# A change to a kernel

A Trainium2 kernel in Tile. Each change is traced through the code before it is run; then its result is given, and at the end why.

## The inputs

From the reference program:

~~~python
D_MODEL = 1024
BATCH = 1
SEQ = 1024
DEPTH = 1
DEC_BATCH = 8
DEC_SEQ = 1
PAST_LEN = 2048
PAGE_SIZE = 128
WINDOW = 128
ATT_BLOCK = 128
HEAD_DIM = 64
N_Q_HEADS = 8
N_KV_HEADS = 2
GQA_GROUP = N_Q_HEADS // N_KV_HEADS
ATT_WIDTH = N_Q_HEADS * HEAD_DIM
KV_WIDTH = N_KV_HEADS * HEAD_DIM
N_BUCKETS = 32
MAX_DISTANCE = WINDOW
M_HEADS = 4
M_DV = (D_MODEL // 2) // M_HEADS
M_DK = M_DV // 2
M_WIDTH = M_HEADS * M_DV
M_QK_WIDTH = M_HEADS * M_DK
MLSTM_CHUNK = 64
D_FF = -(-8 * D_MODEL // (3 * 256)) * 256
N_IN = ATT_WIDTH + 2 * KV_WIDTH + 2 * M_QK_WIDTH + 2 * M_WIDTH + 2 * M_HEADS + 2 * D_MODEL
EPS = 1e-6
NEG = -1e30
kernel_name = 'hybrid_swa_sink_mlstm_decoder_step'
_drawn_inputs = setup_inputs
def setup_inputs(seed: int = 0) -> dict:
    key = jax.random.key(seed)
    ks = jax.random.split(key, 24)
    f32 = jnp.float32
    def nrm(k, shape, scale):
        return scale * jax.random.normal(k, shape, f32)
    win_buf = min(WINDOW, PAST_LEN)
    b_if = jnp.stack([nrm(ks[9], (DEPTH, M_HEADS), 0.1),
                      jnp.linspace(3.0, 6.0, M_HEADS)[None, :] + nrm(ks[10], (DEPTH, M_HEADS), 0.1)], axis=1)
    return {
        'x_prompt': nrm(ks[0], (BATCH, SEQ, D_MODEL), 1.0),
        'x_sample': nrm(ks[1], (DEC_BATCH, DEC_SEQ, D_MODEL), 1.0),
        'cache_k_win': nrm(ks[2], (DEPTH, DEC_BATCH, win_buf, N_KV_HEADS, HEAD_DIM), 1.0),
        'cache_v_win': nrm(ks[3], (DEPTH, DEC_BATCH, win_buf, N_KV_HEADS, HEAD_DIM), 1.0),
        'state_mlstm_C': nrm(ks[4], (DEPTH, DEC_BATCH, M_HEADS, M_DV, M_DK), 0.1),
        'state_mlstm_n': nrm(ks[5], (DEPTH, DEC_BATCH, M_HEADS, M_DK), 0.1),
        'state_mlstm_m': nrm(ks[6], (DEPTH, DEC_BATCH, M_HEADS), 1.0),
        'rel_bias': nrm(ks[7], (N_BUCKETS, N_Q_HEADS), 0.1),
        'w_in': nrm(ks[8], (DEPTH, D_MODEL, N_IN), D_MODEL ** -0.5),
        'b_if': b_if,
        'sinks': nrm(ks[11], (DEPTH, N_Q_HEADS), 0.5),
        'g_attn_norm': 1.0 + nrm(ks[12], (DEPTH, D_MODEL), 0.05),
        'g_head': 1.0 + nrm(ks[13], (DEPTH, M_WIDTH), 0.05),
        'w_att_out': nrm(ks[14], (DEPTH, ATT_WIDTH, D_MODEL), ATT_WIDTH ** -0.5),
        'w_mlstm_out': nrm(ks[15], (DEPTH, M_WIDTH, D_MODEL), M_WIDTH ** -0.5),
        'w_out': nrm(ks[16], (DEPTH, D_MODEL, D_MODEL), D_MODEL ** -0.5),
        'g_ffn_norm': 1.0 + nrm(ks[17], (DEPTH, D_MODEL), 0.05),
        'w_gate': nrm(ks[18], (DEPTH, D_MODEL, D_FF), D_MODEL ** -0.5),
        'w_up': nrm(ks[19], (DEPTH, D_MODEL, D_FF), D_MODEL ** -0.5),
        'w_down': nrm(ks[20], (DEPTH, D_FF, D_MODEL), D_FF ** -0.5),
        'g_final': 1.0 + nrm(ks[21], (D_MODEL,), 0.05),
    }
def setup_inputs(seed=0):
    import zlib
    import numpy as np
    out = dict(_drawn_inputs(seed))
    spreads = {}
    factors = {'rel_bias': 7.089, 'sinks': 8.0, 'g_head': 3.493}
    for name, (base, spread) in spreads.items():
        noise = np.random.default_rng([zlib.crc32(name.encode()), seed]).standard_normal(out[name].shape)
        drawn = base * np.exp(spread * noise) if base else spread * noise
        out[name] = __import__('jax').numpy.asarray(drawn.astype(out[name].dtype))
    for name, factor in factors.items():
        out[name] = (out[name] * factor).astype(out[name].dtype)
    return out
~~~

## The kernel

This version passes the check below. Parts that the changes do not touch are left out, as marked.

~~~python
import itertools
import math
from contextlib import ExitStack
import numpy as np
import concourse.bass as bass
import concourse.tile as tile
from concourse import mybir
from concourse._compat import with_exitstack
F32 = mybir.dt.float32
F32R = mybir.dt.float32r
BF16 = mybir.dt.bfloat16
AF = mybir.ActivationFunctionType
# ... lines 13 to 16 left out
P = 128
D = 1024
NP = 1024
NS = 8
NT = NP + NS
CW = 344
NCH = 3
CHUNKS = (0, 344), (344, 688), (688, 1032)
KD = D // P
NB = NP // P
DFF = 2816
# ... lines 28 to 34 stand in the diff
MS = (11, 2, 6)
AS = (6, 4, 2, 1, 2, 1)
ROWS = 8
PER_M = 4.85
Z_OFF = [0, 1, 2, 2, 3, 4, 0]
LAST = (4, 5)
# ... lines 41 to 48 stand in the diff
IN_ORDER = (ET.PE, ET.SP, ET.Pool)
C_Q, C_K, C_V, C_MQ, C_MK, C_MV, C_O, C_I, C_GA, C_GM = (
    0, 512, 640, 768, 1024, 1280, 1792, 2304, 2312, 3336)
def _bucket(dist):
    n = np.maximum(dist, 0)
    nf = np.maximum(n, 1).astype(np.float32)
    big = 16 + (np.log(nf / np.float32(16)) / np.float32(math.log(8.0)) * np.float32(16)).astype(np.int32)
    return np.where(n < 16, n, np.minimum(big, 31))
# ... lines 57 to 73 left out
def decoder_step(ctx, tc, x_prompt, x_sample, cache_k, cache_v, st_c, st_n, st_m, rel_bias, w_in, b_if, sinks,
# ... lines 75 to 84 left out
    wp = ctx.enter_context(tc.tile_pool(name="wp", bufs=2))
# ... lines 86 to 90 left out
    dp = ctx.enter_context(tc.tile_pool(name="dp", bufs=1, space=DRAM))
    def U(name, dt=F32, shape=None):
        return up.tile(shape or [P, NT], dt, tag="u", name=name)
    def T(name, shape, dt=F32):
        return tp.tile(shape, dt, tag="t", name=name)
    def S(name, shape, bufs=None):
        return mp.tile(shape, F32, tag="s_" + name, name=name, **({"bufs": bufs} if bufs else {}))
    def ps_g(name):
        return pg.tile([P, 512], F32, tag="g", name=name)
    def ps_a(name):
        return pa.tile([P, 512], F32, tag="a", name=name)
    def ps_t(name):
        return pt.tile([P, 512], F32, tag="t", name=name)
# ... lines 104 to 117 left out
    gbc = U("gbc", shape=[P, D])
# ... lines 119 to 125 left out
    def x_load(t):
        xt = U(f"x{t}", shape=[P, D])
        sp.dma_start(xt[0:rows[t], :], x_tok[t])
        xs.append(xt)
    class Slice:
# ... lines 131 to 134 left out
        own = False
        def load(self):
            self.st = U("ws_" + self.name, shape=[P, 8 * P]) if self.own else wp.tile([P, 8 * P], F32, tag="ws", name="ws_" + self.name)
            for dst, src in self.srcs:
                sp.dma_start(dst(self.view(self.st)), src)
        def parts(self):
            if self.own:
                return [U(n + self.name, F32R, [P, 8 * P]) for n in ("wh_", "wl_")]
            return [wp.tile([P, 8 * P], F32R, tag=n, name=n + "_" + self.name) for n in ("wh", "wl")]
        def split(self):
            hi, lo = self.parts()
            n = self.nk * self.width
            m = 1 if n < 1024 else 2
            for i in range(m):
                ns = slice(i * n // m, (i + 1) * n // m)
                split(hi[:, ns], lo[:, ns], self.st[:, ns])
            self.w = self.view(hi), self.view(lo)
    class KeptSlice(Slice):
        def split(self):
            Slice.split(self)
# ... lines 155 to 157 left out
    class AgainSlice:
        own = False
        def __init__(self, first, tags):
            self.first, self.tags, self.name = first, tags, first.name + "b"
        def load(self):
            pass
        def split(self):
            t = [wp.tile([P, 8 * P], F32R, tag=tag, name=f"w{'hl'[q]}_{self.name}") for q, tag in enumerate(self.tags)]
# ... lines 166 to 171 left out
    def gemm(ps, w, rhs, cs, tick=None):
# ... lines 173 to 180 left out
        for k in range(n):
            hh, hl = rhs[k]
            passes = [(w[1], hh), (w[0], hl), (w[0], hh)]
            for i, (a, b) in enumerate(passes):
# ... lines 185 to 187 left out
    def split(hi, lo, src):
        act.activation(hi, src, AF.Copy)
        tt(dve, lo, src, hi.bitcast(F32), ALU.subtract)
# ... lines 191 to 198 left out
    class GateSlice(Slice):
        def __init__(self):
            Slice.__init__(self, "if", KD, [(whole, wi[:, C_I:C_I + 8].rearrange("(k p) c -> p k c", p=P))], width=8)
        def split(self):
            big, hi = self.parts()
            pool.memset(big.bitcast(F32), 0.0)
            split(hi[:, 0:64], hi[:, 64:128], self.st[:, 0:64])
            big = big.rearrange("p (k c) -> p k c", c=P)
            for q in range(4):
                pool.tensor_copy(big[:, :, 32 * q:32 * q + 4],
                                hi[:, 64 * (q // 2):64 * (q // 2) + 64].rearrange("p (k c) -> p k c", c=8)[:, :, 4 * (q % 2):4 * (q % 2) + 4].bitcast(F32))
# ... lines 210 to 214 left out
    class Side:
# ... lines 216 to 218 left out
            self.gens.extend(g)
        def step(self, n):
            while n > 0 and self.gens:
                try:
                    next(self.gens[0])
                    n -= 1
                except StopIteration:
                    self.gens.pop(0)
# ... lines 227 to 232 stand in the diff
        n = len(nc.cur_bb.bb.instructions)
# ... lines 234 to 239 stand in the diff
    def start(tiles):
        sl = [p[0] for t in tiles for p in t.prods]
        queue = [w for w in sl if not w.own]
        for t in range(4):
            x_load(t)
            if t == 0:
                sp.dma_start(gbc, g_attn[0].partition_broadcast(P))
        for i in range(FIRST):
            sl[i].load()
            x_load(4 + i)
        x_load(8)
        loads, splits = queue[2:], queue[2:]
# ... lines 252 to 265 left out
        sl[0].split()
        norm_c(2, v2)
        sl[1].split()
        loads.pop(0).load()
        loads.pop(0).load()
        side.add(skewed([(t,) for t in range(3, NB + 1)], [norm_a, norm_b, norm_t, norm_c], [0, 1, 2, 3]), small_loads())
        return sl, loads, splits
    def run(tiles, jobs, sl, loads, splits):
        last = {}
# ... lines 275 to 280 stand in the diff
                started.add(t)
                if tile_.before:
                    tile_.before()
            if tile_.pre:
                tile_.pre(c)
            rate = tile_.per / sum(len(rhs) for _, rhs in tile_.prods)
            def tick():
                acc[0] += rate
                if acc[0] >= 1.0 - 1e-9:
                    acc[0] -= 1.0
                    side.step(1)
            pss = []
            for i, (w, rhs) in enumerate(tile_.prods):
                if tile_.mm:
                    ps = tile_.mm(w, tick)
                else:
# ... lines 297 to 307 stand in the diff
                sl[n + 2].split()
            if n + 1 == START and not mark:
                mark.append(len(nc.cur_bb.bb.instructions))
    def call(f, *a):
        f(*a)
        yield
    def rstd(v):
        dve.tensor_scalar(v, v, 1.0 / D, EPS, op0=ALU.mult, op1=ALU.add)
        tt(pool, v, v, nhalf[0:v.shape[0], 0:v.shape[1]], ALU.pow)
# ... lines 317 to 319 left out
    tiles, jobs = [], []
# ... lines 321 to 331 left out
    def norm_t(t, _=None):
# ... lines 333 to 335 left out
        for g in range(2):
            tps = (ps_t if t % 2 else ps_a)(f"xT{t}_{g}")
# ... lines 338 to 342 left out
    def norm_c(t, vs):
        ts_ = slice(t * P, t * P + rows[t])
        for g in range(2):
            split(hhw[g][:, :, ts_], hlw[g][:, :, ts_], vs[g])
    gcol = kp.tile([P, 12], F32, name="gcol")
    def gcol_job():
        gps = ps_t("gps")
# ... lines 350 to 368 left out
    def gate_rows():
# ... lines 370 to 411 left out
        for j in range(2):
            for u in range(2):
                pool.dma_start(decc[64 * u:64 * u + 64, j, :], d_dec[2 * j + u:2 * j + u + 1, :].to_broadcast([64, 8]))
        yield
        cols = kp.tile([P, NB, 4, 4], F32, name="cols")
        for g in range(2):
            ps = ps_t(f"mc{g}")
            for j in range(4):
# ... lines 420 to 426 stand in the diff
        act.copy(gs, ps3[0:NS, 0:8])
        yield d_bm, decc, cols, gs, d_int
    hm = [U(f"hm{j}") for j in range(4)]
    cst_c = [kp.tile([P, P + 1], F32, name=f"cst{j}") for j in range(2)]
    ahead = {}
    def mlstm_z(c):
        if c in ahead:
            return ahead.pop(c)
# ... lines 435 to 443 left out
    def mlstm_w(c, st):
# ... lines 445 to 447 left out
        main_line(tt, dve, bmb, bmb, maskT.unsqueeze(1).to_broadcast([P, 4, P]), ALU.add)
        for hd in range(4):
            act.activation(bmb[:, hd, :], bmb[:, hd, :], AF.Exp, bias=col[:, 0, hd:hd + 1])
        if c > 0:
            for j in range(2):
                main_line(tt, dve, kq[:, 2 + j, :], kq[:, 2 + j, :], mq[j][:, t0], ALU.mult)
        return bmb, kq, col
    def mlstm_a(c, st):
# ... lines 456 to 460 left out
        for u in range(2):
            o = 64 * u
            sps = ps_a(f"ms{c}_{u}")
# ... lines 464 to 466 left out
        vps = ps_t(f"mvt{c}")
# ... lines 468 to 470 left out
        kps = ps_t(f"mkt{c}")
# ... lines 472 to 476 left out
    def mlstm_b(c, st):
        bmb, va, kq, kw, col = st
        num = T(f"num{c}", [P, 2, 2, P + 1])
        for u in range(2):
            yps = ps_a(f"my{c}_{u}")
# ... lines 482 to 489 left out
    def mlstm_u(c, st):
        num, va, kw, col = st
        ps = ps_a(f"mu{c}")
# ... lines 493 to 520 left out
    def mlstm_d(c, num):
        t0 = slice(c * P, (c + 1) * P)
        hps = ps_t(f"mh{c}")
# ... lines 524 to 527 left out
    def mlstm_state_out():
        for j in range(2):
            ps = ps_t(f"co{j}")
# ... lines 531 to 535 left out
    def mlstm_sample():
# ... lines 537 to 539 left out
        ps1 = ps_t("sp1")
# ... lines 541 to 544 left out
        ps2 = ps_t("sp2")
# ... lines 546 to 551 left out
        dg = dp.tile([2, NS, 4], F32, name="dg")
# ... lines 553 to 555 left out
        for i in range(2):
            pool.dma_start(dg[i], rows_out[3][:, 4 * i:4 * i + 4])
# ... lines 558 to 562 left out
        for i in range(2):
            pool.dma_start(g[:, i:i + 1], rep(dg[i].rearrange("b (h o) -> (b h) o", o=1), 1))
# ... lines 565 to 568 left out
        cc = U("scc", shape=[P, 1024])
        cc2 = U("scc2", shape=[P, 1024])
        t1 = U("st1", shape=[P, 1024])
# ... lines 572 to 579 left out
        main_line(tt, dve, w[:, 0:1], g[:, 2:3], g[:, 1:2], ALU.add)
# ... lines 581 to 586 left out
        main_line(lambda: dve.tensor_scalar(k, k, w[:, 2:3], None, op0=ALU.mult))
# ... lines 588 to 592 left out
        for i in range(2):
            t3 = t1.rearrange("p (v d) -> p v d", d=64)
            c3 = cs[i].rearrange("p (v d) -> p v d", d=64)
            tt(dve, t3, v[:, 16 * i:16 * i + 16].unsqueeze(2).to_broadcast(b3), k.unsqueeze(1).to_broadcast(b3), ALU.mult)
            dve.scalar_tensor_tensor(out=cs[i], in0=cs[i], scalar=w[:, 0:1], in1=t1, op0=ALU.mult, op1=ALU.add)
            sp.dma_start(so[:, i * 1024:(i + 1) * 1024], cs[i])
            yield
            tt(dve, t3, c3, q.unsqueeze(1).to_broadcast(b3), ALU.mult)
            dve.tensor_reduce(num[:, 16 * i:16 * i + 16], t3, axis=AX.X, op=ALU.add)
# ... lines 602 to 613 left out
        ps = ps_t("sps")
# ... lines 615 to 624 left out
        ps4 = ps_t("sph")
# ... lines 626 to 632 left out
    biasp = [U(f"bias{kv}", shape=[P, 4, 256]) for kv in range(2)]
# ... lines 634 to 658 left out
    def bias_tables():
# ... lines 660 to 663 left out
        ps = ps_t("bt")
# ... lines 665 to 675 left out
        ps2 = ps_t("bts")
# ... lines 677 to 679 left out
    vtok = U("vtok", shape=[P, NB, P])
# ... lines 681 to 691 left out
    def v_tokens():
        for g in range(2):
            ps = ps_t(f"vt{g}")
# ... lines 695 to 699 left out
        ps = ps_a("kt")
# ... lines 701 to 705 left out
    def q_parts(i, bp):
        z = T(f"az{i}_{bp}", [P, 2, 256], F32R)
        for kv in range(2):
            hs, ls = (slice(64 * o, 64 * o + 64) for o in (kv, 1 - kv))
            q = qT[i][hs, 2 * bp * P:(2 * bp + 2) * P]
            act.activation(z[hs, kv], q, AF.Copy)
            tt(dve, z[ls, kv], q, z[hs, kv].bitcast(F32), ALU.subtract)
        zq[i, bp] = z
    def attn_a(i, bp):
        prs = [T(f"ap{i}_{bp}_{kv}", [P, 2, 256]) for kv in range(2)]
        z = zq.pop((i, bp))
        pr = lambda n, nk: prs[n // 2][:, n % 2, 0:nk]
        mx = S("amx", [P, 4], 3)
        nks = [P if 2 * bp + u == 0 else 2 * P for u in range(2)]
        spss = [ps_a(f"as{i}_{bp}_{kv}") for kv in range(2)]
        for u in range(2):
            for kv in range(2):
                b, nk = 2 * bp + u, nks[u]
                out = spss[kv][:, u * 256:u * 256 + nk]
                ks_ = slice((b + 1) * P - nk, (b + 1) * P)
                pe.matmul(out, z[:, kv, u * P:(u + 1) * P], ka[kv][:, ks_], start=True, stop=False)
                pe.matmul(out, z[:, kv, u * P:(u + 1) * P], kl[kv][:, ks_], start=False, stop=True)
        for kv in range(2):
            for u in range(2):
# ... lines 730 to 737 stand in the diff
        v2 = lambda t: t.rearrange("p (kv u) -> p kv u", u=2)
        dve.scalar_tensor_tensor(out=v2(nm), in0=v2(mx), scalar=-1.0, in1=hv(nsink), op0=ALU.mult, op1=ALU.min)
        sm = S("asm", [P, 4], 3)
        es = S("aes", [P, 4], 3)
        tt(dve, v2(es), hv(sink), v2(nm), ALU.add)
        act.activation(es, es, AF.Exp)
        for n in range(4):
            nk = nks[n % 2]
            act.activation(pr(n, nk), pr(n, nk), AF.Exp, bias=nm[:, n:n + 1], accum_out=sm[:, n:n + 1])
# ... lines 747 to 752 left out
    def attn_c(i, bp, st):
        prs, nks = st
        pTs = []
        for u in range(2):
            nkb = nks[u] // P
            tps = ps_t(f"at{i}_{bp}_{u}")
# ... lines 759 to 762 left out
            pT = T(f"apt{i}_{bp}_{u}", [P, 512])
# ... lines 764 to 771 left out
    def attn_d(i, bp, st):
        pTs, nks = st
        yps = ps_a(f"ay{i}_{bp}")
        for u in range(2):
            b, nkb = 2 * bp + u, nks[u] // P
# ... lines 777 to 782 left out
        act.copy(yat[i][:, 2 * bp * P:(2 * bp + 2) * P], yps[:, 0:256])
# ... lines 784 to 799 left out
    def attn_sample():
        sc = slice(NP, NT)
        ks = U("ks", shape=[P, NS, P])
        vs = U("vs", shape=[P, NS, P])
        sp.dma_start(ks, cache_k[0].rearrange("b j k d -> j b (k d)"))
        sp.dma_start(vs, cache_v[0].rearrange("b j k d -> j b (k d)"))
        ps = ps_t("snew")
# ... lines 807 to 817 left out
        kst = U("kst", shape=[P, NS, P])
        for g in range(2):
            ps = ps_t(f"kst{g}")
# ... lines 821 to 832 left out
        ps = ps_t("ssT")
# ... lines 834 to 839 left out
        ps = ps_t("ss")
# ... lines 841 to 855 left out
        ps = ps_t("spt")
# ... lines 857 to 861 left out
        ps = ps_t("spv")
# ... lines 863 to 870 left out
    def plain(sl, dst, scale, per, before=None):
# ... lines 872 to 874 left out
        tiles.append(Tile([(sl, h)], evac, per, before))
    rows_out = []
    def rows_job():
# ... lines 878 to 881 left out
        main_line(lambda: rows_out.extend(next(g)))
        for c in range(AHEAD):
            ahead[c] = mlstm_z(c)
        yield
    tiles.append(Tile([(GateSlice(), h)], if_evac, 3))
# ... lines 887 to 892 left out
    def mlstm_start():
        main = skewed([(c,) for c in range(NB)], [mlstm_z, mlstm_a, mlstm_b, mlstm_u, mlstm_c, mlstm_d, mlstm_w], Z_OFF)
        side.add(among(main, mlstm_sample(), EVERY[0]), call(mlstm_state_out), call(k_parts), *[call(q_parts, 0, n) for n in range(LEAD)])
    def attn_start():
        side.drain()
        v_tokens()
        main = skewed([(i, bp) for i in range(4) for bp in range(4)], [attn_a, attn_c, attn_d], A_OFF)
# ... lines 900 to 907 left out
    def o_tile(j):
        def before():
# ... lines 910 to 920 left out
        return Tile([(w1(C_O + j * P, f"o{j}"), h)], evac, PER_A, before)
    tiles.extend(o_tile(j) for j in range(4))
    ym, ya, mixm, mixed = [], [], [None] * KD, []
    def pair_split(dst, src, gate=False):
        def pre(c):
# ... lines 926 to 928 left out
            for j in range(4):
                if gate and c:
                    main_line(lambda: act.activation(zo[j][:, cs], zo[j][:, cs], AF.Sigmoid))
                    head_gate(j, cs)
                split(dst[j][0][:, cs], dst[j][1][:, cs], src[j][:, cs])
        return pre
    def gm_tile(j):
        def before():
# ... lines 937 to 944 left out
        return Tile([(w1(C_GM + j * P, f"gm{j}"), h), (wcols(w_ml[0], 0, 4, j * P, f"wm{j}"), ym)], evac, 0, before, pair_split(ym, hm, True) if j == 0 else None)
    tiles.extend(gm_tile(j) for j in range(KD))
    def ga_tiles(j):
        sgs = []
        def before():
# ... lines 950 to 952 left out
        def evac_gate(c, ps):
            sgs.append(S("sg1", [P, CW], 3))
            act.activation(sgs[-1], ps[:, 0:CW], AF.Sigmoid)
        def evac_product(c, ps):
            cs = slice(c * CW, (c + 1) * CW)
            sg = sgs.pop(0)
            tt(dve, sg, ps[:, 0:CW], sg, ALU.mult)
            tt(dve, mixm[j][:, cs], mixm[j][:, cs], sg, ALU.add)
            if j == KD - 1 and c < 2:
                mix_split(0, 0, range(KD - 1) if c == 0 else [KD - 1])
        def evac(c, ps, ps2):
            evac_gate(c, ps)
# ... lines 965 to 971 stand in the diff
    X = {}
    XG = {}
    mixed = {}
    xr = {}
    ssq = {}
    pools = {}
    def V(name, dt=F32, shape=None):
        return pools["vp"].tile(shape or [P, 4, HB], dt, tag="v", name=name)
    def ps_d(name):
        return pools["pd"].tile([P, 2, 512], F32, tag="d", name=name)
    def cols_of(s, th):
        return slice(th * HT + s * HB, th * HT + (s + 1) * HB)
# ... lines 984 to 993 left out
    def residual():
        for k in range(KD):
            if k % 4 == 0:
                for s in range(2):
                    for th in range(2):
                        X[s, th, k // 4] = U(f"x1_{s}{th}{k // 4}", shape=[P, 4, HB])
            q, o = k // 2, k % 2 * P
            for b0, pieces in PIECES:
                tps = ps_t(f"xr{b0}_{k}")
                for j in range(4):
                    pe.transpose(tps[:, j * P:(j + 1) * P], xr[q, b0 + j][:, o:o + P], ident)
                for c, a, b in pieces:
                    act.copy(X[c % 2, c // 2, k // 4][:, k % 4, a - c * HB:b - c * HB], tps[:, a - b0 * P:b - b0 * P])
                yield
            tps = ps_t(f"xr{NB}_{k}")
            pe.transpose(tps[:, 0:NS], xr[q, NB][0:NS, o:o + P], ident[0:NS, 0:NS])
            act.copy(X[1, 1, k // 4][:, k % 4, HB - NS:HB], tps[:, 0:NS])
# ... lines 1011 to 1013 left out
    def mix_split(s, th, ks):
        for kh in range(2):
            for n in "hl":
                if (n, s, th, kh) not in mixed:
                    nm = f"m{n}{s}{th}{kh}"
                    mixed[n, s, th, kh] = U(nm, F32R, [P, 4, HB]) if (s, th) == (0, 0) else V(nm, F32R)
        for k in ks:
            hi, lo = (mixed[n, s, th, k // 4][:, k % 4, :] for n in "hl")
            split(hi, lo, mixm[k][:, cols_of(s, th)])
    def mix_rest():
        for th in range(2):
            for k in range(0, KD, 4):
                mix_split(1, th, range(k, k + 4))
                yield
    d_x1 = [dp.tile([P, NT], F32, name=f"d_x1_{j}") for j in range(KD)]
    def wo_start():
        early.close()
        banks.close()
# ... lines 1032 to 1037 stand in the diff
    kept = {}
    def wo_tile(s, j):
        if s == 0:
            w = kept[j] = KeptSlice(f"wo{j}", KD, [(whole, w_out[0][:, j * P:(j + 1) * P].rearrange("(k p) c -> p k c", p=P))])
        else:
            w = AgainSlice(kept[j], ("ws", "ws") if j in (0, 3, 5, 7) else ("wh", "wl"))
        def before():
            if s == 0 and j == 0:
                wo_start()
# ... lines 1047 to 1051 left out
            if j == 0:
                ssq[s] = T(f"ssq{s}", [P, 2, HB])
            if j % 4 == 0:
                for th in range(2):
                    XG[s, th, j // 4] = U(f"xg{s}{th}{j // 4}", shape=[P, 4, HB])
            if s == 0 and j == 7:
                UP[0].load_x()
                UP[0].load_y()
        def half(ps, w_, th, tick):
            for k in range(KD):
                hi, lo = (mixed[n, s, th, k // 4][:, k % 4, :] for n in "hl")
                for i, (a, b) in enumerate(((w_.w[1], hi), (w_.w[0], lo), (w_.w[0], hi))):
                    pe.matmul(ps[:, th, 0:HB], a[:, k, :], b, start=(k == 0 and i == 0), stop=(k == KD - 1 and i == 2))
                if k % 2:
                    tick(k)
        def add_half(ps, th):
            x = X[s, th, j // 4][:, j % 4, :]
            tt(dve, x, ps[:, th, 0:HB], x, ALU.add)
            q = ssq[s][:, th] if j == 0 else T(f"sq{s}{j}{th}", [P, HB])
# ... lines 1071 to 1074 left out
        def mm(w_, tick):
            ps = ps_d(f"wo{s}_{j}")
            for th in range(2):
                half(ps, w_, th, lambda k: tick())
# ... lines 1079 to 1089 left out
        def mm_last(w_, tick):
            pss = [ps_d(f"wo{s}_{j}{th}") for th in range(2)]
            half(pss[0], w_, 0, lambda k: None)
# ... lines 1093 to 1097 left out
            main_line(first)
            half(pss[1], w_, 1, lambda k: main_line(rr_sums, 1, 0) if k == 3 else None)
# ... lines 1100 to 1104 left out
        def after():
            if j % 4 == 3 and (s, j) != (1, KD - 1):
                x1_store(s, j // 4)
            if s == 1 and j in EARLY_OPS:
                main_line(UP[0].prep, *EARLY_OPS[j])
                main_line(prep_rest)
        if (s, j) == (1, KD - 1):
            return Tile([(w, [None] * KD)], evac_last, 6, before, None, mm_last, after)
        return Tile([(w, [None] * KD)], evac, 6, before, None, mm, after)
# ... lines 1114 to 1117 left out
    tiles.extend(wo_tile(s, j) for s in range(2) for j in range(KD))
    TB = {}
# ... lines 1120 to 1127 left out
    def rr_sums(s, th):
        ps = ps_t(f"rs{s}{th}")
        sums_, last_ = ssq[s]
        for i, (o, n) in enumerate(BLK):
            for q, t in enumerate((sums_[:, th], last_[th])):
# ... lines 1133 to 1137 left out
    def rr_diag(s, th):
        dg = T(f"dg{s}{th}", [P, HB])
        for i, (o, n) in enumerate(BLK):
            dve.tensor_scalar(dg[0:n, o:o + n], ident[0:n, 0:n], rr[s, th][0:n, i:i + 1], None, op0=ALU.mult)
        return dg
    def rr_rows(s, th, dg):
        ps = ps_t(f"rr{s}{th}")
        for o, n in BLK:
            pe.matmul(ps[:, o:o + n], ones[0:n, :], dg[0:n, o:o + n], start=True, stop=True)
        return ps
    def f_gen(s, th, kh, ps):
        x = XG[s, th, kh]
        tt(dve, x, x, ps[:, 0:HB].unsqueeze(1).to_broadcast([P, 4, HB]), ALU.mult)
    class Blocks:
        def __init__(self, s):
            self.s = s
            self.b11, self.b12, self.b21, self.b22 = XG[s, 0, 0], XG[s, 1, 0], XG[s, 0, 1], XG[s, 1, 1]
# ... lines 1155 to 1161 stand in the diff
        def t4(self):
            tt(dve, self.b21, self.b21, self.t2_, ALU.subtract)
        def src(self, n):
            return (self.b11, None, self.b21, self.b11, self.b12, self.b22, self.b21)[n] if n != 1 else self.t2_
        def hi(self, n):
            mk = V if n in (0, 2, 1, 4) else (lambda a, dt: U(a, dt, [P, 4, HB]))
            t = mk(f"Th{n}_{self.s}", F32R)
            TB[self.s, n] = t, mk(f"Tl{n}_{self.s}", F32R)
            act.activation(t, self.src(n), AF.Copy)
        def lo(self, n):
            hi, lo = TB[self.s, n]
            tt(dve, lo, self.src(n), hi.bitcast(F32), ALU.subtract)
    def norm2(s):
# ... lines 1175 to 1181 left out
        rows_ = []
        for th in range(2):
            rows_.append(rr_rows(s, th, rr_diag(s, th)))
            yield
        B = Blocks(s)
        f = lambda th, kh: f_gen(s, th, kh, rows_[th])
        for steps in ((lambda: f(0, 0), lambda: B.hi(0), lambda: f(0, 1)), (lambda: B.hi(2), lambda: B.lo(0), lambda: f(1, 0)),
                      (lambda: B.lo(2), B.t1, lambda: f(1, 1)), (B.t2, lambda: B.hi(1), B.t3), (lambda: B.hi(4), lambda: B.lo(1), lambda: B.hi(3)),
                      (lambda: B.lo(4), lambda: B.hi(5), B.t4), (lambda: B.lo(3), lambda: B.hi(6)), (lambda: B.lo(5), lambda: B.lo(6))):
# ... lines 1191 to 1193 left out
    SEQ = (2, 1, 4, 3, None, 5, 6)
    pend = []
    class Visit:
        def __init__(self, name, nk, half):
            self.name, self.nk, self.half = name, nk, half
            self.ops, self.sums, self.box = {}, {}, {}
        def load_x(self):
            self.X = U(f"X{self.name}", shape=[P, 2 * self.nk * P])
            self.fill(self.X, 0)
        def load_y(self):
            if self.half:
                self.Y = U(f"Y{self.name}", shape=[P, 2 * self.nk * P])
            else:
                self.Y = wp.tile([P, 2 * self.nk * P], F32, tag="ws", name=f"Y{self.name}")
            self.fill(self.Y, 1)
# ... lines 1209 to 1215 left out
                self.sums[i] = T(f"S{i}{self.name}", [P, self.nk, P])
                tt(dve, self.sums[i], a, b, op)
            return self.sums[i]
        def prep(self, *ns):
            for n in ns:
                if n in (0, 2, 6):
                    src = self.blk(*{0: (0, 0), 2: (0, 1), 6: (1, 1)}[n])
                else:
# ... lines 1224 to 1230 stand in the diff
                self.ops[n] = o
        def view(self, t, sets):
            return t[:, sets[0]:sets[-1] + 1, 0:HB]
        def small(self, name, sets):
            return T(f"{name}{self.name}_{sets[0]}", [P, len(sets), HB])
        def product(self, n, sets):
            bank = "b" if n == 2 else "d" if n in (4, 6) else "a"
            first = n in (0, 2, 4)
# ... lines 1239 to 1241 left out
            for s in sets:
                for k in range(self.nk):
                    hi, lo = self.act(n, s, k)
                    for i, (a, b) in enumerate(((o[:, 1, k], hi), (o[:, 0, k], lo), (o[:, 0, k], hi))):
                        pe.matmul(ps[:, s, 0:HB], a, b, start=(first and k == 0 and i == 0), stop=(k == self.nk - 1 and i == 2),
                                  skip_group_check=not first)
    def prep_rest():
        while pend:
            lo, src, hi = pend.pop(0)
            tt(dve, lo, src, hi.bitcast(F32), ALU.subtract)
    class UpVisit(Visit):
# ... lines 1253 to 1255 left out
        def fill(self, t, kh):
            v = t.rearrange("p (w k c) -> p w k c", w=2, c=P)
            for i, w in enumerate((w_gate, w_up)):
# ... lines 1259 to 1263 left out
        def after(self, n, sets):
            box, now, later = self.box, [], []
            s0, s1 = sets[0], sets[-1] + 1
            get = lambda b: self.view(box[b], sets)
            if n == 0:
                box["p1"] = self.small("p1", sets)
                now.append(lambda: act.copy(box["p1"], get("a")))
            elif n == 2:
                box["s1"] = self.small("s1", sets)
                (later if sets == (0,) else now).extend([lambda: tt(dve, box["s1"], get("b"), box["p1"], ALU.add),
                                                         lambda: act.activation(box["s1"], box["s1"], AF.Silu)])
            elif n == 1:
                box["U2"] = self.small("U2", sets)
                now.append(lambda: act.copy(box["U2"], get("a")))
            elif n == 3:
                box["V"] = self.small("V", sets)
                now.append(lambda: act.copy(box["V"], get("a")))
                def c22():
                    if "uu" not in box:
                        box["uu"] = U(f"uu{self.m}", shape=[P, 2, 2, HB])
                    tt(dve, box["uu"][:, 1, s0:s1], get("d"), box["V"], ALU.add)
                later.append(c22)
            elif n == 5:
                box["s2"] = self.small("s2", sets)
                now.append(lambda: act.activation(box["s2"], get("a"), AF.Silu))
                later.append(lambda: tt(dve, box["uu"][:, 1, s0:s1], box["uu"][:, 1, s0:s1], box["s2"], ALU.mult))
            elif n == 6:
                u1 = box["uu"][:, 0, s0:s1]
                now.append(lambda: tt(dve, u1, get("d"), box["U2"], ALU.add))
                later.append(lambda: tt(dve, u1, u1, box["s1"], ALU.mult))
            return now, later
# ... lines 1295 to 1302 left out
    class DownVisit(Visit):
# ... lines 1304 to 1306 left out
        def load_x(self):
            pass
        def load_y(self):
            t = wp.tile([P, 4 * self.nk * P], F32, tag="ws", name=f"Y{self.name}")
            self.XY = t.rearrange("p (e k c) -> p e k c", e=2, c=2 * P)
            src = w_down[0][2 * self.i0 * P:2 * (self.i0 + self.nk) * P, 2 * self.q * P:2 * (self.q + 1) * P]
            for e in range(2):
                sp.dma_start(self.XY[:, e], src.rearrange("(k e p) c -> e p k c", e=2, p=P)[e])
        def blk(self, r, c):
            return self.XY[:, c, :, r * P:(r + 1) * P]
        def act(self, n, s, k):
            return tuple(t[:, s * HB:(s + 1) * HB] for t in TA[self.i0 + k, n])
        def after(self, n, sets):
            box, now, later = self.box, [], []
# ... lines 1321 to 1323 left out
            if n == 0:
                now.append(lambda: add(0, 0, get("a")))
            elif n == 2:
                now.append(lambda: add(0, 0, get("b")))
            elif n == 1:
                box["U2"] = self.small("U2", sets)
                now.append(lambda: act.copy(box["U2"], get("a")))
                later.append(lambda: add(1, 0, box["U2"]))
            elif n == 3:
                box["V"] = self.small("V", sets)
                now.append(lambda: act.copy(box["V"], get("a")))
                later.append(lambda: add(1, 1, box["V"]))
                later.append(lambda: add(1, 1, get("d")))
            elif n == 5:
                now.append(lambda: add(0, 1, get("a")))
            elif n == 6:
                now.append(lambda: add(1, 0, get("d")))
            return now, later
    d_t = [dp.tile([2, P, 7, HT], F32, name=f"d_t{i}") for i in range(NPAIR)]
    d_u = {m: dp.tile([2, P, NT], F32, name=f"d_u{m}") for m in range(2 * NPAIR, NM)}
    class Pair:
        def __init__(self, i, e, o):
            self.i, self.e, self.o = i, e.flat(), o.flat()
        def new(self, name, shape, mk=V, dt=F32R):
            return mk(f"{name}_{self.i}", dt, shape)
# ... lines 1349 to 1382 left out
    class KeptPair(Pair):
        def s0(self):
            self.t12 = self.new("t12", [P, 2, HT], V, F32)
            tt(dve, self.t12[:, 0], self.e[:, 1], self.e[:, 0], ALU.subtract)
            tt(dve, self.t12[:, 1], self.o[:, 1], self.t12[:, 0], ALU.subtract)
        def parts(self, name, src, a, b):
            hi, lo = self.new("h" + name, [P, 2, HT]), self.new("l" + name, [P, 2, HT])
            act.activation(hi, src, AF.Copy)
            TA[self.i, a] = hi[:, 0], lo[:, 0]
            TA[self.i, b] = hi[:, 1], lo[:, 1]
            return lambda: tt(dve, lo, src, hi.bitcast(F32), ALU.subtract)
        def s1(self):
            l12 = self.parts("12", self.t12, 3, 1)
            self.t34 = self.new("t34", [P, 2, HT], V, F32)
# ... lines 1397 to 1403 left out
        def s2(self):
            self.rest.append(self.parts("o", self.o, 2, 5))
            self.rest.pop(0)()
        def s3(self):
            self.rest.append(self.parts("34", self.t34, 4, 6))
            self.rest.pop(0)()
        def s4(self):
            self.rest.pop(0)()
        def s5(self):
            pass
    def u_split(v):
        flat = v.box["uu"].rearrange("p a b c -> p (a b c)")
        hi = V(f"uh{v.m}", F32R, [P, NT])
        def a():
            act.activation(hi, flat, AF.Copy)
            pool.dma_start(d_u[v.m][0], hi.bitcast(F32))
        def b():
            tt(dve, flat.bitcast(F32R), flat, hi.bitcast(F32), ALU.subtract)
            pool.dma_start(d_u[v.m][1], flat.bitcast(F32))
        return a, b
    def x1_load(j, mk):
        x1[j] = mk(f"x1_{j}", F32, [P, NT])
        sp.dma_start(x1[j], d_x1[j])
    TILES = [[(k, n) for n in (0, 2, 1, 4, 3, 5, 6) for k in SETS[g] if k != KEPT] for g in range(len(SETS))]
    HOME = ["V" * 7, "U" * 11 + "V" * 3, "V" * 13 + "U", "U" * 10 + "V" * 4, "V" * 12 + "U" * 2]
    def t_load(g, a, b):
        for i in range(a, min(b, len(TILES[g]))):
            p, n = TILES[g][i]
            t = (V if HOME[g][i] == "V" else U)(f"ta{p}_{n}", F32R, [P, 2, HT])
            sp.dma_start(t.bitcast(F32), d_t[p][:, :, POS[n], :].rearrange("q p c -> p q c"))
            TA[p, n] = t[:, 0], t[:, 1]
    UP = [UpVisit(m) for m in range(NM)]
    DOWN = [DownVisit(g, q) for g in range(len(SETS)) for q in range(KD // 2)]
    VL = UP + DOWN
    tail = [wcols(w_down[0], 2 * NPAIR * P, 2, g * 512, f"wl{g}", 512) for g in range(2)]
    for t in tail:
        t.own = True
    tail_u = []
    def tail_load():
        for m in range(2 * NPAIR, NM):
            t = [V(f"tu{q}{m}", F32R, [P, NT]) for q in range(2)]
# ... lines 1445 to 1447 left out
    def ml(f, *a):
        return lambda: main_line(f, *a)
    def hooks_of(i):
        hk = {j: [] for j in range(-1, 7)}
        v = VL[i]
        hk[0].append(ml(v.prep, 6))
        if i + 1 < len(VL):
            for j, n in zip(range(1, 7), (0, 2, 1, 4, 3, 5)):
                hk[j].append(ml(VL[i + 1].prep, n))
        else:
            hk[1].append(ml(prep_rest))
        if i + 2 < len(VL):
            hk[1].append(VL[i + 2].load_y)
            hk[5].insert(0, VL[i + 2].load_x)
        if i < NM - 2 and i % 2 == 0 and i >= 2 or i == NM - 1:
            def start(i=i):
                p = (KeptPair if i == NM - 1 else Pair)((i - 2) // 2, VL[(i - 2) // 2 * 2], VL[(i - 2) // 2 * 2 + 1])
                main_line(p.s0)
                for j, s in zip(range(2, 7), (p.s1, p.s2, p.s3, p.s4, p.s5)):
                    hk[j].append(ml(s))
            hk[1].append(start)
        if i in (NM + 1, NM + 2):
            def start(i=i):
                a, b = u_split(VL[i - 3])
                hk[2].append(ml(a))
                hk[3].append(ml(b))
            hk[1].append(start)
        if i == NM - 2:
            hk[2].append(lambda: t_load(0, 0, 2))
            hk[5].append(lambda: t_load(0, 2, 4))
            hk[6].append(lambda: t_load(0, 4, 6))
        if i == NM - 1:
            hk[0].append(lambda: (t_load(0, 6, 7), x1_load(0, V), x1_load(1, V)))
            hk[5].append(lambda: x1_load(2, U))
# ... lines 1482 to 1493 stand in the diff
        if i == len(VL) - 2:
            hk[1].extend([lambda: tail[0].load(), lambda: tail[1].load()])
        if i == len(VL) - 1:
            hk[0].append(ml(tail[0].split))
            hk[1].append(ml(tail[1].split))
        return hk
    def feed_forward():
        side.drain()
        dg, rows_ = [], []
        B = Blocks(1)
        hk = {j: [] for j in range(-1, 7)}
        def hook(i, *f):
# ... lines 1506 to 1518 stand in the diff
        later = []
        def step(v, n, sets, hk_, first):
# ... lines 1521 to 1529 stand in the diff
                for g in later:
                    main_line(g)
                later[:] = lag
                for g in now:
                    main_line(g)
        for idx, (v, sets, own, nxt, hk) in enumerate(items):
            if hk is None:
# ... lines 1537 to 1545 stand in the diff
                else:
                    step(v, n, sets, hk[j], idx == 0)
        for g in later:
            main_line(g)
        for j in range(KD):
            assert x1[j] is not None
    jobs.extend((t, c) for c in range(NCH) for t in range(FIRST))
    jobs.extend((t, c) for t in range(FIRST, len(tiles)) for c in range(1 if tiles[t].mm else NCH))
    for t in tiles[2:FIRST]:
        t.prods[0][0].own = True
# ... lines 1556 to 1560 left out
    gf = U("gf", shape=[P, D])
# ... lines 1562 to 1564 left out
    def fin_half(t, g):
        n = rows[t]
        if g == 0:
            fin[t] = U(f"yo{t}", shape=[P, D]), sq.tile([P, 3], F32, tag="fss", name=f"fss{t}", bufs=3), [], len(fin)
        ot, ss, pss, pos = fin[t]
        ps = (ps_a, ps_t)[pos % 2](f"yt{t}_{g}")
# ... lines 1571 to 1580 left out
    def fin_out(t):
        n = rows[t]
        ot, ss, pss, pos = fin[t]
        dve.scalar_tensor_tensor(out=ot[0:n, 0:512], in0=pss[0][0:n, :], scalar=ss[0:n, 2:3], in1=gf[0:n, 0:512],
                                 op0=ALU.mult, op1=ALU.mult)
        act.activation(ot[0:n, 512:D], pss[1][0:n, :], AF.Copy, scale=ss[0:n, 2:3])
        tt(pool, ot[0:n, 512:D], ot[0:n, 512:D], gf[0:n, 512:D], ALU.mult)
        sp.dma_start(y_tok[t], ot[0:n, :])
    def fin_gain(t, g):
        n = rows[t]
        ot, ss, pss, pos = fin[t]
        gs = slice(g * 512, (g + 1) * 512)
        tt(dve, ot[0:n, gs], pss[g][0:n, :], gf[0:n, gs], ALU.mult)
    def fin_last(t):
        n = rows[t]
        ot, ss, pss, pos = fin[t]
        dst = y_tok[t].rearrange("t (g d) -> g t d", g=2)
        dve.tensor_scalar(ot[0:n, 0:512], ot[0:n, 0:512], ss[0:n, 2:3], None, op0=ALU.mult)
# ... lines 1599 to 1608 stand in the diff
            yield
# ... lines 1610 to 1616 stand in the diff
        hi, lo = tail[j // 4].w
        js = slice((j % 4) * P, (j % 4 + 1) * P)
        ps = ps_g(f"fl{j}_{a}")
        gemm(ps, (hi[:, :, js], lo[:, :, js]), tail_u, cs)
        tt(dve, x1[j][:, cs], ps[:, 0:wid], x1[j][:, cs], ALU.add)
    def fl_tail():
        for a, wid, toks in ((0, 512, (0, 1, 2, 3)), (768, 264, (8, 6, 7)), (512, 256, LAST)):
            for j in range(KD):
# ... lines 1625 to 1634 left out
        main_line(last_rows, *toks)
# ... lines 1636 to 1649 left out
    for n, i in enumerate(nc.cur_bb.bb.instructions):
# ... lines 1651 to 1663 left out
def kernel(**inputs):
# ... lines 1665 to 1673 left out
    for name in _INS:
        a = _np.ascontiguousarray(inputs[name])
        arrays[f"in_{name}_dram"] = a
        args.append(nc.dram_tensor(f"in_{name}_dram", a.shape, _mybir.dt.from_np(a.dtype), kind="ExternalInput").ap())
    for i, (shape, dtype) in enumerate(_OUTS):
        dt = _mybir.dt.from_np(_np.dtype(dtype))
        args.append(nc.dram_tensor(f"out_{i}_dram", shape, dt, kind="ExternalOutput").ap())
# ... lines 1681 to 1684 left out
~~~

## The check

Each version is built for the chip and then run in the instruction-level simulator with its race detector on. The run must end, and the outputs must be finite and agree with the reference within bounds. A version can fail by a data race, a semaphore race, a deadlock, NaN or inf, wrong values, a read of memory that it has not written, or a refusal by the build. The simulator fills memory that was never written with NaN and refuses most reads of bytes that still belong to an earlier tile. Tile gives a tile its slot at its first write; tiles of one tag take their slots in the order in which the code first writes them, while other ready work may be reordered; a deadlock over slots is found when the kernel is built.

## Change 1, to the kernel above

~~~diff
--- before.py
+++ after.py
@@ -28,7 +28,7 @@
 NEG = -1e30
 EPS = 1e-6
 NM = DFF // P
-EARLY_OPS = {3: (1,), 4: (5, 0), 5: (2,), 6: (4, 3, 6)}
+EARLY_OPS = {3: (1,), 4: (5, 0), 5: (2, 4), 6: (3, 6)}
 HB = 258
 HT = NT // 2
 FIRST = 4
@@ -41,8 +41,8 @@
 WARM = (22, 3, 3, 4)
 START = 4
 PER_A = 2.7
-AHEAD = 1
-LEAD = 1
+AHEAD = 2
+LEAD = 3
 A_OFF = [0, 2, 3]
 EVERY = (2, 2)
 ET = mybir.EngineType
@@ -227,6 +227,7 @@
         def drain(self):
             self.step(1 << 30)
     side = Side()
+    late = []
     mark = []
     line = set()
     def main_line(f, *a):
@@ -234,6 +235,7 @@
         f(*a)
         line.update(range(n, len(nc.cur_bb.bb.instructions)))
     class Tile:
+        last_first = False
         def __init__(self, prods, evac, per=0.0, before=None, pre=None, mm=None, after=None):
             self.prods, self.evac, self.per, self.before, self.pre, self.mm, self.after = prods, evac, per, before, pre, mm, after
     acc = [0.0]
@@ -275,6 +277,10 @@
         for n, (t, c) in enumerate(jobs):
             last[t] = n
         started = set()
+        def next_split():
+            main_line(splits.pop(0).split)
+            if loads:
+                loads.pop(0).load()
         for n, (t, c) in enumerate(jobs):
             tile_ = tiles[t]
             if t not in started:
@@ -297,11 +303,11 @@
                     ps = ps_g(f"{w.name}_{c}")
                     gemm(ps, w.w, rhs, slice(*CHUNKS[c]), tick)
                 pss.append(ps)
-                if last[t] == n and splits and not w.own:
-                    main_line(splits.pop(0).split)
-                    if loads:
-                        loads.pop(0).load()
+                if last[t] == n and splits and not w.own and not tile_.last_first:
+                    next_split()
             main_line(tile_.evac, c, *pss)
+            if last[t] == n and tile_.last_first:
+                late.append(next_split)
             if tile_.after:
                 tile_.after()
             if n + 2 < FIRST and len(sl) > FIRST and not mark:
@@ -420,7 +426,7 @@
                 pe.transpose(ps[:, j * P:(j + 1) * P], rw[:, (4 * g + j) * P:(4 * g + j + 1) * P], ident)
             for j in range(4):
                 dve.tensor_copy(cols[:, 4 * g + j], ps[:, j * P:(j + 1) * P].rearrange("p (q r) -> p q r", r=32)[:, :, 0:4])
-        ps3 = ps_t("sp3")
+        ps3 = ps_a("sp3")
         pe.transpose(ps3[0:NS, 0:4], igr[0:4, NP:NT], ident[0:4, 0:4])
         pe.transpose(ps3[0:NS, 4:8], lfr[0:4, NP:NT], ident[0:4, 0:4])
         gs = kp.tile([NS, 8], F32, name="gs")
@@ -730,8 +736,8 @@
                 n, nk = 2 * kv + u, nks[u]
                 dve.tensor_tensor_reduce(out=pr(n, nk), in0=spss[kv][:, u * 256:u * 256 + nk], in1=biasp[kv][:, i, 256 - nk:256],
                                          scale=1.0, scalar=NEG, op0=ALU.add, op1=ALU.max, accum_out=mx[:, n:n + 1])
-        n = 4 * i + bp + LEAD
-        if n < 16:
+        n = 4 * i + bp + 1
+        if LEAD <= n < 16:
             q_parts(n // 4, n % 4)
         nm = S("anm", [P, 4], 3)
         hv = lambda t: t.rearrange("p (kv i) -> p kv i", i=4)[:, :, i:i + 1].to_broadcast([P, 2, 2])
@@ -965,7 +971,9 @@
             evac_product(c, ps2)
         prods = (w1(C_GA + j * P, f"ga{j}"), h), (att_slice(j), ya)
         if j == KD - 1:
-            return Tile([prods[0]], evac_gate, 0, before), Tile([prods[1]], evac_product, 0)
+            two = Tile([prods[0]], evac_gate, 0, before), Tile([prods[1]], evac_product, 0)
+            two[1].last_first = True
+            return two
         return Tile(list(prods), evac, 0, before, pair_split(ya, yat) if j == 0 else None),
     for j in range(KD):
         tiles.extend(ga_tiles(j))
@@ -1032,6 +1040,7 @@
         pools["vp"] = ctx.enter_context(tc.tile_pool(name="vp", bufs=18, side="right", reuse_waits="tile"))
         pools["pd"] = stage3.enter_context(tc.tile_pool(name="pd", bufs=3, space=PSUM, reuse_waits="tile"))
         main_line(mix_split, 0, 1, range(KD))
+        late.pop()()
         res = residual()
         side.add(itertools.islice(res, 6), mix_rest(), res)
     stage3 = ExitStack()
@@ -1155,7 +1164,7 @@
         def t1(self):
             tt(dve, self.b11, self.b12, self.b11, ALU.subtract)
         def t2(self):
-            self.t2_ = V(f"t2_{self.s}")
+            self.t2_ = V(f"t2_{self.s}") if self.s == 0 else U(f"t2_{self.s}", shape=[P, 4, HB])
             tt(dve, self.t2_, self.b22, self.b11, ALU.subtract)
         def t3(self):
             tt(dve, self.b12, self.b22, self.b12, ALU.subtract)
@@ -1224,7 +1233,7 @@
                     src = self.weight_sum({1: 2, 3: 1, 4: 3, 5: 4}[n])
                 nm, sh = f"op{n}{self.name}", [P, 2, self.nk, P]
                 tag = {0: "wh", 4: "wh", 2: "wl", 3: "wl"}.get(n)
-                o = wp.tile(sh, F32R, tag=tag, name=nm) if tag else U(nm, F32R, sh)
+                o = V(nm, F32R, sh) if self.half and n in (3, 4) else wp.tile(sh, F32R, tag=tag, name=nm) if tag else U(nm, F32R, sh)
                 act.activation(o[:, 0], src, AF.Copy)
                 prep_rest()
                 pend.append((o[:, 1], src, o[:, 0]))
@@ -1482,12 +1491,12 @@
             hk[6].append(lambda: x1_load(3, U))
         if i >= NM:
             g, q = divmod(i - NM, 4)
-            if g == 0 and 0 < q < 3:
-                hk[0].append(lambda: x1_load(2 * q + 2, U))
-                hk[3].append(lambda: x1_load(2 * q + 3, U))
+            if g == 0 and q < 2:
+                hk[0].append(lambda: x1_load(2 * q + 4, U))
+                hk[3].append(lambda: x1_load(2 * q + 5, U))
             if g + 1 < len(SETS):
-                for j, a in {0: ((2, 0), (4, 1), (6, 2)), 1: ((1, 3), (3, 4), (4, 5), (6, 6)),
-                             2: ((1, 7), (2, 8), (4, 9), (6, 10)), 3: ((1, 11), (2, 12), (3, 13))}[q]:
+                for j, a in {0: ((2, 0), (5, 1)), 1: ((1, 2), (4, 3), (6, 4)), 2: ((1, 5), (2, 6), (4, 7), (5, 8), (6, 9)),
+                             3: ((1, 10), (2, 11), (3, 12), (4, 13))}[q]:
                     hk[j].append(lambda a=a: t_load(g + 1, a, a + 1))
         if i == len(VL) - 3:
             hk[5].append(tail_load)
@@ -1506,13 +1515,15 @@
             hk[i].extend(ml(g) for g in f)
         f = lambda th, kh: f_gen(1, th, kh, rows_[th])
         main_line(lambda: dg.append(rr_diag(1, 0)))
+        UP[1].load_x()
         hook(-1, lambda: rows_.append(rr_rows(1, 0, dg[0])), lambda: rr_sums(1, 1), lambda: x1_store(1, 1))
-        hook(0, lambda: f(0, 0), lambda: B.hi(0), lambda: dg.append(rr_diag(1, 1)), lambda: f(0, 1), lambda: B.hi(2), lambda: B.lo(0), lambda: B.lo(2))
-        hk[0].append(lambda: (UP[1].load_x(), UP[1].load_y()))
-        hook(1, lambda: rows_.append(rr_rows(1, 1, dg[1])), lambda: f(1, 0), B.t1, lambda: f(1, 1), B.t2)
-        hook(3, lambda: B.hi(3), B.t3)
-        hook(5, lambda: B.hi(1), lambda: B.hi(4), lambda: B.lo(1), lambda: B.lo(4), lambda: B.lo(3))
-        hook(6, lambda: UP[1].prep(0), prep_rest, lambda: B.hi(5), B.t4, lambda: B.lo(5), lambda: B.hi(6), lambda: B.lo(6))
+        hk[-1].append(UP[1].load_y)
+        hook(0, lambda: f(0, 0), lambda: B.hi(0), lambda: f(0, 1), lambda: B.hi(2), lambda: dg.append(rr_diag(1, 1)), lambda: B.lo(0), lambda: B.lo(2))
+        hook(1, lambda: rows_.append(rr_rows(1, 1, dg[1])))
+        hook(3, lambda: f(1, 0), B.t1, lambda: UP[1].prep(0), prep_rest, lambda: f(1, 1))
+        hook(6, B.t2, B.t3)
+        more = [(0, (lambda: B.hi(1), lambda: B.hi(4), lambda: B.lo(1))), (1, (lambda: B.hi(3), lambda: B.lo(4), lambda: B.lo(3))),
+                (2, (lambda: B.hi(5), lambda: B.lo(5), B.t4)), (3, (lambda: B.hi(6), lambda: B.lo(6)))]
         items = [(UP[0], (0,), True, None, hk)]
         for i, v in enumerate(VL):
             items.append((v, (1,) if i == 0 else (0, 1), i == 0, VL[i + 1] if i + 1 < len(VL) else None, None))
@@ -1521,9 +1532,9 @@
             v.product(n, sets)
             now, lag = v.after(n, sets)
             if first:
-                for g in now + later:
+                for g in now + (lag if n == 3 else []) + later:
                     main_line(g)
-                later[:] = lag
+                later[:] = lag if n != 3 else []
             for h in hk_:
                 h()
             if not first:
@@ -1537,9 +1548,11 @@
                 hk = hooks_of(idx - 1)
                 if idx == 1:
                     hk[0], hk[1] = hk[0][1:], hk[1][1:]
+                    for j, g in more:
+                        hk[j][:0] = [ml(x) for x in g]
             if own:
                 step(v, 0, sets, hk[-1], idx == 0)
-            for j, n in enumerate(SEQ):
+            for j, n in enumerate(SEQ if idx != 1 else (2, None, 1, 4, 3, 5, 6)):
                 if n is None:
                     if nxt:
                         step(nxt, 0, (0, 1), hk[j], idx == 0)
@@ -1599,10 +1612,10 @@
         act.activation(ot[0:n, 512:D], ot[0:n, 512:D], AF.Copy, scale=ss[0:n, 2:3])
         sp.dma_start(dst[0], ot[0:n, 0:512])
         act.dma_start(dst[1], ot[0:n, 512:D])
-    late = []
+    held = []
     def fin_late():
-        if late:
-            fin_out(late.pop())
+        if held:
+            fin_out(held.pop())
     def finish(toks):
         for t in toks:
             fin_half(t, 0)
@@ -1610,7 +1623,7 @@
             fin_half(t, 1)
             fin_stat(t)
             fin_late()
-            late.append(t)
+            held.append(t)
             yield
     def fl_job(j, a, wid):
         cs = slice(a, a + wid)
~~~

### Trace

1. Hunks in order.
   - `EARLY_OPS`: op4 of `UP[0]` moves from after wo tile 6 to after tile 5.
   - `AHEAD` 1 to 2, `LEAD` 1 to 3: earlier `mlstm_z` and `q_parts` tiles.
   - `late`, `last_first`, `next_split`: one weight split moves into `wo_start`.
   - `sp3`: PSUM tag "t" to "a".
   - `attn_a`: new `n` and guard.
   - `t2_1`: tag "v" to "u".
   - `prep`: ops 3 and 4 of a half visit go from `wh`/`wl` to "v".
   - `hooks_of`: `x1_load` of 4 to 7 and `t_load` placed at other points.
   - `feed_forward`: hooks reshuffled, `more` added, another product order for idx 1, and `c22` run at once in idx 0.
   - `late` of the final stage renamed `held`.

2. `LEAD`. `call(q_parts, 0, n)` for n in 0..2 fills `zq[0,0]`, `zq[0,1]`, `zq[0,2]`. `attn_a` at index 0 gives n=1 and at index 1 n=2, both skipped by `LEAD <= n`. Index 2 gives n=3 and writes `zq[0,3]`; index 14 writes 15; index 15 gives 16 and stops. Each `zq.pop` meets exactly one entry. Three `az` tiles are live at the start, when no `ap` tile is yet. The steady state holds about three iterations of `ap` pairs, so the start should not be the peak of tag "t".

3. `AHEAD`. `ahead[0]` and `ahead[1]` are filled after `rows_out`; `if c in ahead: return ahead.pop(c)` returns each once. The body of `mlstm_z` and the "t" buffer count are left out, so slot pressure cannot be summed.

4. `sp3` in tag "a": it is transposed into, read by `act.copy(gs, ps3[0:NS, 0:8])`, and dead. The pa pool holds same-shaped tiles and nothing keeps this one.

5. Can `late.pop()` meet an empty list? Jobs run tile by tile after `FIRST`. The last c of `two[1]` executes `late.append(next_split)` after its evac. The next job is wo tile (0,0), whose `before` calls `wo_start` and pops it. The deferred split is two slices ahead, hence wo1, and wo0 was split at the end of the gate tile. wo1 is needed only one tile later. Its `wh`/`wl` slots come from a slice whose matmuls are already emitted. The final-stage list is named `held` in every printed use, so it does not shadow the first `late`.

6. V slots, 18. During s=1 the tiles are `mixed` for (1,0) and (1,1), 2·2·2 = 8; `Th`/`Tl` of n 0, 2, 1, 4 for s=0, 8; and `t2_0`, 1. That is 17. op4 makes 18. Does op3 at j=6 overflow? It needs `t2_0` released by `B.t4`, giving 8+8+2 = 18. `t4` of `norm2(0)` is in its sixth step group, while each wo tile up to j=6 grants 6 side steps; from j=1, where `norm2(0)` is added, to the end of j=6 that is 36. The start of `norm2` and its yields are partly left out, but the margin looks ample.

7. V in `feed_forward`. `mixed` frees 8. `TB[1,·]` takes 8, with `TB[0,·]` 8 and two ops: 18 exactly. `t2_1` would have been the nineteenth, and it now goes to "u". Its shape 4·258 = 1032 equals NT. The op shape is 2·4·128 = 1024, which fits too.

8. `wh`/`wl`, two slots each. op0 of `UP[0]` takes a `wh` slot. With op4 gone to V, op0 of `UP[1]`, prepared at idx 0 hook 3, takes the slot of wo (1,6), whose reads are over. `UP[1]` op2 at idx 1 j=2 takes the second `wl`. If `UP[1]` is not half, op4 at j=4 needs op0 of `UP[0]`, last read in the own step of idx 1; op3 at j=5 needs op2, last read at j=0. If it is half, they replace ops read at j=3 and j=4 in V. Both close.

9. idx 0 and `Blocks(1)`. Hook 0: `f(0,0)`, hi0, `f(0,1)`, hi2, diag, lo0, lo2. `rr_sums(1, 1)` precedes the diag, in hook -1. Hook 1: `rows_[1]`. Hook 3: `f(1,0)`, `t1` (overwrites b11 after lo0), `f(1,1)`. Hook 6: `t2` reads b22 and the new b11; `t3` overwrites b12 after `t1` read it. Every input is made before its use.

10. idx 1 order (2, None, 1, 4, 3, 5, 6).
    - Products 0 and 2 use TB from idx 0.
    - Product 1 at j=2: hi1 and lo1 in `more` 0.
    - Product 4 at j=3: hi4 at 0, lo4 at 1.
    - Product 3 at j=4: both at 1.
    - Product 5 at j=5: both at 2.
    - Product 6 at j=6: `t4` at 2, after lo2; hi6 and lo6 at 3.
    - `hk[0][1:], hk[1][1:]` removes the preps of op6 of `UP[0]` and op0 of `UP[1]`, both done earlier. None is missing or doubled.

11. PSUM "d", three tiles. At idx 1: a, b, then the next visit's a at j=1 make three. d at j=3 needs b, which is drained because for sets (1,) the `s1` add is in `now`. The a bank of `UP[0]` keeps accumulating through 1, 3, 5 in its own tile, as `p1` is copied first. The next visit has its own `box`. `ps_t`: rows of th=0 are dead at `f(0,1)`, before the rows of th=1.

12. idx 0, n=3: `now + lag` runs the `V` copy, then `c22`, which reads `get("d")` holding product 4. Product 6 adds to d only afterwards. The order is right, and `later` is cleared so nothing runs twice. The lag of product 6 uses `box["s1"]` in the own step of idx 1, before product 2 replaces it.

13. U slots. `UP[1].load_x()` now comes before `x1_store(1, 1)`. Could it wait for a slot which that store frees? op1, op5, op6, the s=0 `Th`/`Tl` of n 3, 5, 6 and XG likely leave the pool partly empty once `UP[0]` X and Y are summed. The "u" count is left out, so this stays open.

14. Down stage. `x1_load`: q=0 gives 4, 5; q=1 gives 6, 7. `t_load` indices are 0,1 / 2,3,4 / 5..9 / 10..13: each of 14 once. With g=0, "u" tiles loaded by the end of q=1 number 4+5 = 9, the same as before (7+2); by q=2 it is 14 against 15. Only q=0 grows by one, just after the Up operands are released.

15. Weighing. Values, names and order close everywhere they are printed. The riskiest new access is op3 in the full V ring; it closes by `t2_1` moved to U and `t4` emitted early. What remains is a slot deadlock in "u" or "t", whose sizes are unseen. A pass is the forecast.

Verdict before the run: it passes the check (chance of passing: 77 in 100).

### Result

The version passed the check. It also gave the right result on a Trainium2 chip.

## Why change 1 passed

A near version deadlocked:

~~~text
DeadlockException: Deadlock detected!
Tile Tl4_1_7944 (needed by I-7978, InstTensorTensor from kernel.py::105) is waiting for a slot of tag 'v' of pool 'vp' (bufs=18); all of that tag's slots are held by Th0_0_7281, Th0_1_7811, Th1_0_7334, Th1_1_7940, Th2_0_7306, Th2_1_7815, Th4_0_7344, Th4_1_7943, Tl0_0_7282, Tl0_1_7812, Tl1_0_7335, Tl1_1_7941, Tl2_0_7307, Tl2_1_7816, Tl4_0_7345, op3f0_7675, op4f0_7612, t2_1_7907.
If the tiles on a line above must be live at the same time, raise bufs= for their tag or give some of them another tag.
  line 1694, in kernel: with _tile.TileContext(nc) as tc:
~~~

From that version to this one:

~~~diff
--- before.py
+++ after.py
@@ -1165,5 +1165,5 @@
             tt(dve, self.b11, self.b12, self.b11, ALU.subtract)
         def t2(self):
-            self.t2_ = V(f"t2_{self.s}")
+            self.t2_ = V(f"t2_{self.s}") if self.s == 0 else U(f"t2_{self.s}", shape=[P, 4, HB])
             tt(dve, self.t2_, self.b22, self.b11, ALU.subtract)
         def t3(self):
~~~

The place most likely to break was the full `v` ring (`bufs=18`) around the start of `UP[0]`'s second half. The pass holds because `t2` now gives `t2_1` a `u` tile when `self.s` is 1.

Demand on `v` there is 8 activation parts for s=0 (`Th`/`Tl` of 0, 1, 2, 4), 8 for s=1, and `op3f0` and `op4f0`, which `prep` moved to `V`. That makes exactly 18.

In the near version `t2_1` was a nineteenth. Its message lists 18 holders: 15 `Th`/`Tl` tiles, both ops and `t2_1`, with `Tl4_1` waiting. `B.lo(4)`, in `more` entry 1, writes `Tl4_1`. None of the holders can leave first. Product 4 at j=3 needs `Tl4_1`, product 3 at j=4 comes later still, and `op4f0` and `op3f0` are held for them. The s=0 parts are still needed by later Up visits. The last printed reader of `t2_1` is `B.t4`, in entry 2, after `B.lo(4)`. That main-line order kept `B.t4` from running earlier is likely; the message does not say so.

The rule comes from the message: live tiles of one tag may not exceed its `bufs`. The two versions differ only in the `t2_` line.

The trace in hindsight. Step 7 decided it: 8 + 8 + 2 = 18, with `t2_1` the nineteenth; the message confirms the count. Step 15 names op3 as the riskiest access, while the tile left without a slot in the near run was `Tl4_1`; step 7 covers both. Step 6's 8+8+2 before `feed_forward` also recounts. The pass settles the open slot doubts of step 13 (`u`), step 3 and step 15 (`t`) as far as the build goes. Steps 2, 3, 6, 8 and 13 rested partly on left-out lines or an estimate: the `t` and `u` buffer counts, the start of `norm2`, and whether `UP[1]` is half.

To carry over. When a change moves operand tiles into an already full tag, list every tile of that tag live at the tightest point, short-lived temporaries included. Check that the last reader of some holder comes before the next first write.
